# A change to a kernel

A Trainium2 kernel in raw Bass. Each change is traced through the code before it is run; then its result is given, and at the end why.

## The inputs

From the reference program:

~~~python
D_MODEL = 1024
BATCH = 1
SEQ = 1024
DEPTH = 1
HEAD_DIM = 64
DSA_HEADS = 8
IDX_HEADS = 8
IDX_DIM = 64
TOPK_MAX = 256
SWA_HEADS = 8
SWA_KV_HEADS = 2
WINDOW = 128
BLOCK = 128
MEM_TOKENS = 256
MEM_HEADS = 4
MEM_HEAD_DIM = D_MODEL // MEM_HEADS
D_MIX = (DSA_HEADS + SWA_HEADS) * HEAD_DIM
D_FF = 4 * D_MODEL
ROPE_THETA = 10000.0
LN_EPS = 1e-5
DEEPNORM_ALPHA = (2.0 * DEPTH) ** 0.25
DEEPNORM_BETA = (8.0 * DEPTH) ** -0.25
IN_SIZES = (DSA_HEADS * HEAD_DIM, HEAD_DIM, HEAD_DIM,
            IDX_HEADS * IDX_DIM, IDX_DIM, IDX_HEADS,
            SWA_HEADS * HEAD_DIM, SWA_KV_HEADS * HEAD_DIM, SWA_KV_HEADS * HEAD_DIM)
IN_COLS = sum(IN_SIZES)
kernel_name = "hymba_dsa_swa_sink_deepnorm_layer"
_drawn_inputs = setup_inputs
def setup_inputs(seed: int = 0) -> dict:
    key = jax.random.key(seed)
    ks = jax.random.split(key, 20)
    f32 = jnp.float32
    n = lambda k, shape, s: jax.random.normal(k, shape, f32) * s
    x = n(ks[0], (BATCH, SEQ, D_MODEL), 1.0)
    mem = n(ks[1], (BATCH, MEM_TOKENS, D_MODEL), 1.0)
    positions = jnp.broadcast_to(jnp.arange(SEQ, dtype=jnp.int32)[None, :], (BATCH, SEQ))
    return {
        "x": x,
        "mem": mem,
        "positions": positions,
        "w_in": n(ks[2], (DEPTH, D_MODEL, IN_COLS), D_MODEL ** -0.5),
        "b_in": n(ks[3], (DEPTH, IN_COLS), 0.01),
        "swa_sinks": n(ks[4], (DEPTH, SWA_HEADS), 0.5),
        "w_o": n(ks[5], (DEPTH, D_MIX, D_MODEL), D_MIX ** -0.5 * DEEPNORM_BETA),
        "ln1_g": 1.0 + n(ks[6], (DEPTH, D_MODEL), 0.02),
        "ln1_b": n(ks[7], (DEPTH, D_MODEL), 0.02),
        "wq_mem": n(ks[8], (DEPTH, D_MODEL, D_MODEL), D_MODEL ** -0.5),
        "wk_mem": n(ks[9], (DEPTH, D_MODEL, D_MODEL), D_MODEL ** -0.5),
        "wv_mem": n(ks[10], (DEPTH, D_MODEL, D_MODEL), D_MODEL ** -0.5),
        "wo_mem": n(ks[11], (DEPTH, D_MODEL, D_MODEL), D_MODEL ** -0.5 * DEEPNORM_BETA),
        "ln2_g": 1.0 + n(ks[12], (DEPTH, D_MODEL), 0.02),
        "ln2_b": n(ks[13], (DEPTH, D_MODEL), 0.02),
        "w_up": n(ks[14], (DEPTH, D_MODEL, D_FF), D_MODEL ** -0.5 * DEEPNORM_BETA),
        "w_down": n(ks[15], (DEPTH, D_FF, D_MODEL), D_FF ** -0.5 * DEEPNORM_BETA),
        "ln3_g": 1.0 + n(ks[16], (DEPTH, D_MODEL), 0.02),
        "ln3_b": n(ks[17], (DEPTH, D_MODEL), 0.02),
    }
def setup_inputs(seed=0):
    import zlib
    import numpy as np
    out = dict(_drawn_inputs(seed))
    spreads = {}
    factors = {'b_in': 8.0,
     'swa_sinks': 8.0,
     'ln1_g': 2.723,
     'ln1_b': 2.851,
     'ln2_g': 7.972,
     'ln2_b': 7.419,
     'ln3_g': 8.168,
     'ln3_b': 8.213}
    for name, (base, spread) in spreads.items():
        noise = np.random.default_rng([zlib.crc32(name.encode()), seed]).standard_normal(out[name].shape)
        drawn = base * np.exp(spread * noise) if base else spread * noise
        out[name] = __import__('jax').numpy.asarray(drawn.astype(out[name].dtype))
    for name, factor in factors.items():
        out[name] = (out[name] * factor).astype(out[name].dtype)
    return out
~~~

## The kernel

This version passes the check below. Parts that the changes do not touch are left out, as marked.

~~~python
import numpy as np
import concourse.bass as bass
from concourse import mybir
from concourse.alu_op_type import AluOpType as ALU
from contextlib import ExitStack
F32 = mybir.dt.float32
F32R = mybir.dt.float32r
I32 = mybir.dt.int32
U8 = mybir.dt.uint8
U16 = mybir.dt.uint16
BF16 = mybir.dt.bfloat16
ACT = mybir.ActivationFunctionType
AX = mybir.AxisListType
P = 128
SEQ = 1024
D = 1024
FF = 4096
HEAD = 64
HEADS = 8
MEM = 256
# ... lines 21 to 23 left out
NT = SEQ // P
NK = D // P
HALF = 512
ALPHA = 2.0 ** 0.25
LN_EPS = 1e-5
# ... lines 29 to 33 left out
V_COLS = HEADS + HEAD + 2 * HEAD
# ... lines 35 to 45 left out
UNITS = [(f, hf) for f in range(N_FF - 2) for hf in range(2)]
N_SINGLE = len(UNITS)
# ... lines 48 to 96 left out
BAND = 2 * P
# ... lines 98 to 108 left out
L_GEMM = L_ATT + ND
L_DOWN = L_GEMM + 3 * 2 * NT
# ... lines 111 to 188 left out
def build_layer(nc, a):
    def place(name, shape, dtype, kb):
        return nc.alloc_sbuf_tensor_at(name, shape, dtype, offset=base + int(kb * 1024))
    base = (nc.sbuf_base + 63) // 64 * 64
    ctx = ExitStack()
    with ctx:
        def sem(name):
            return ctx.enter_context(nc.semaphore(name))
# ... lines 197 to 204 left out
        h_buf = place("h_buf", [P, NT, D], F32, 48)
# ... lines 206 to 260 left out
        gamma = place("gamma", [P, D], F32, 192.5)
        beta = place("beta", [P, D], F32, 196.5)
# ... lines 263 to 280 left out
        inv_freq = place("inv_freq", [P, 1], F32, 207.625)
        eps = place("eps", [P, 1], F32, 207.65625)
        bn = [place(f"bn{s}", [P, 2, 6], F32, 205.5 + s / 16) for s in range(2)]
        mean_var = [place(f"mean_var{s}", [P, 2], F32, 205.625 + s / 32) for s in range(2)]
        std = [place(f"std{s}", [P, 1], F32, 205.6875 + s / 32) for s in range(2)]
        var_eps = place("var_eps", [P, 1], F32, 205.75)
        rstd0 = place("rstd0", [P, 1], F32, 205.78125)
# ... lines 288 to 293 stand in the diff
        mem_inv = place("mem_inv", [P, 2], F32, 206.09375)
        banks = ctx.enter_context(nc.psum_tensor("banks", [P, 8 * HALF], F32))
        ring_a = [banks[:, s * HALF:(s + 1) * HALF] for s in range(2)]
        ring_l = [banks[:, (1 + s) * 2 * HALF:(2 + s) * 2 * HALF] for s in range(2)]
        ring_t = [banks[:, (6 + s) * HALF:(7 + s) * HALF] for s in range(2)]
        ring_i = [banks[:, (1 + s) * 2 * HALF:(2 + s) * 2 * HALF] for s in range(3)]
        v_bank = [banks[:, s * HALF:(s + 1) * HALF] for s in range(8)]
        i_full, i_free = sems("i_full", 3), sems("i_free", 3)
        l_full, l_free = sems("l_full", 2), sems("l_free", 2)
# ... lines 303 to 307 left out
        def filled(eng, sem2, n):
            eng.wait_ge(sem2[n % 2], n // 2 + 1)
        def emptied(eng, sem2, n):
            eng.wait_ge(sem2[n % 2], n // 2 + 1)
        def chunk_used(eng, c):
# ... lines 313 to 316 left out
            filled(eng, a_full if ring == "A" else l_full, n)
# ... lines 318 to 322 left out
        def attended(eng, tile):
            if tile < N_BAND:
                eng.wait_ge(swa_multiplied, PAIRS * (tile + 1))
            else:
                filled(eng, a_full, A_ATT + tile - N_BAND)
        def normalised(eng, tile):
            if tile < N_BAND:
                eng.wait_ge(swa_free, tile + 1)
            else:
                emptied(eng, a_free, A_ATT + tile - N_BAND)
# ... lines 333 to 365 left out
        dve_step = sem("dve_step")
# ... lines 367 to 380 left out
        gb_in = sem("gb_in")
        bn_done = sem("bn_done")
        std_done = sem("std_done")
        ln_done = sem("ln_done")
        mem_bias_done = sem("mem_bias_done")
        mem_prob_done = sem("mem_prob_done")
        sq_done = sem("sq_done")
# ... lines 388 to 393 stand in the diff
        hidden_summed = sem("hidden_summed")
        hidden_rounded = sem("hidden_rounded")
        hidden_ready = sem("hidden_ready")
        seven_full = sem("seven_full")
        seven_added = sem("seven_added")
        qk_dram = nc.dram_tensor("qk_dram", [2, 14 * P, SEQ], F32, kind="Internal").ap()
        g_dram = nc.dram_tensor("g_dram", [NK, P, D], F32, kind="Internal").ap()
# ... lines 401 to 409 left out
        def v_piece(p):
            n = NK * V_COLS // PIECES
            return slice(p * n, (p + 1) * n)
# ... lines 413 to 437 left out
        def _(sp):
            def load_gb(n):
                sp.dma_start(gamma[:], a["gamma"][n].partition_broadcast(P)).then_inc(gb_in, 16)
                sp.dma_start(beta[:], a["beta"][n].partition_broadcast(P)).then_inc(gb_in, 16)
            def load_queries(j):
# ... lines 443 to 449 left out
                for s in range(2):
                    sp.wait_ge(qk_stored[s], 64 * (units // 2))
                if j >= 3:
# ... lines 453 to 455 left out
                    elif before < N_BAND:
                        sp.wait_ge(swa_scored, PAIRS * (before + 1))
# ... lines 458 to 476 left out
            sp.dma_start(raw[0][:, 0:columns_of(0)], source_of(0)).then_inc(raw_in[0], 16)
            for k in range(4):
                sp.dma_start(x_raw[k][:], a["x_t"][k]).then_inc(x_in[k], 16)
            sp.dma_start(pos_i[:], a["positions"].partition_broadcast(P)).then_inc(pos_in, 16)
            sp.dma_start(inv_freq[:], a["inv_freq"]).then_inc(pos_in, 16)
            for k in range(4, 6):
                sp.dma_start(x_raw[k][:], a["x_t"][k]).then_inc(x_in[k], 16)
            sp.dma_start(raw[1][:], source_of(1)).then_inc(raw_in[1], 16)
            for k in range(6, NK):
                sp.dma_start(x_raw[k][:], a["x_t"][k]).then_inc(x_in[k], 16)
            sp.dma_start(b_v[:], a["bias_v"].partition_broadcast(P)).then_inc(consts_in, 16)
            sp.dma_start(sinks[:], a["sinks"].partition_broadcast(P)).then_inc(consts_in, 16)
            for name, tile in CONSTS:
                sp.dma_start(tile[:], a[name]).then_inc(consts_in, 16)
            att_loaded = 3
            for c in range(2, C_MLP + 2):
                if c == C_DQ:
                    for s in range(2):
                        sp.wait_ge(qk_stored[s], 64)
# ... lines 496 to 504 left out
                if c == C_MEM:
                    indexed(sp, i_full, len(IDX) - 1)
                    sp.dma_start(mem_raw[:], a["mem_t"]).then_inc(mem_in, 16)
                    for j in range(3):
                        load_queries(NT - FIRST_TOPK_TILE + j)
                if c == C_MEM + 4:
                    sp.wait_ge(wide_counted, N_EARLY_COUNTS)
# ... lines 512 to 517 left out
                if c == C_MIX + 2:
                    chunk_used(sp, C_MIX - 1)
                    for s in range(2):
                        sp.wait_ge(stored[s], 16 * 4 * MEM_HEADS)
                    attended(sp, 2 * NT - 1)
                    load_gb(0)
                if c == C_U + 1:
                    sp.wait_ge(ln_done, NT)
                    load_gb(1)
                if c == 2:
                    sp.wait_ge(v_w_ready, PIECES)
                else:
                    sp.wait_ge(w_ready, PIECES * (c - 2))
# ... lines 531 to 533 left out
                sp.dma_start(dst, source_of(c)).then_inc(raw_in[c % 2], 16)
            def load_up(f):
                if f == 2:
                    chunk_used(sp, C_MLP - 1)
                else:
                    sp.wait_ge(w_ready, PIECES * (C_MLP + f - 1))
                sp.dma_start(raw_up[:], a["w_up"][f]).then_inc(raw_up_in, 16)
            def load_down(f):
                if f < 2:
                    sp.wait_ge(w_ready, PIECES * (C_MLP + f))
                else:
                    sp.wait_ge(seven_ready, number(f // 2 - 1, (2, 7)[f % 2]) + 1)
                sp.dma_start(raw[f % 2][:], a["w_down"][f]).then_inc(raw_in[f % 2], 16)
# ... lines 547 to 550 left out
            for p in range(1, N_PAIRS):
                load_up(2 * p + 2)
                load_down(2 * p)
                load_down(2 * p + 1)
                load_up(2 * p + 3)
            load_down(N_FF - 2)
# ... lines 557 to 566 stand in the diff
                for h in range(2):
                    pool.wait_ge(q_rounded, 2 * r + h + 1)
                    pool.tensor_tensor(roped[r % 2][h][:].bitcast(F32R), roped[r % 2][h][:],
                                       q_hi[h][:].bitcast(F32), ALU.subtract).then_inc(q_split_late, 1)
            split_before = {C_DQ: (6, 7), C_DQ + 1: (8, 9), C_MEM: (10, 11), C_MEM + 1: (12,), C_MEM + 2: (13,)}
            def split_weights(c, s, n, source):
                for p in range(PIECES):
                    col = slice(p * n // PIECES, (p + 1) * n // PIECES)
                    pool.tensor_scalar(w_hi[s][:, col], source[:, col], 1.0, 1.0, ALU.mult, ALU.mult)\
                        .then_inc(w_rounded, 1)
                for p in range(PIECES):
                    col = slice(p * n // PIECES, (p + 1) * n // PIECES)
                    pool.wait_ge(w_rounded, PIECES * (c - 1) + p + 1)
                    pool.tensor_tensor(w_lo[s][:, col], source[:, col], w_hi[s][:, col].bitcast(F32),
                                       ALU.subtract).then_inc(w_ready, 1)
# ... lines 582 to 594 left out
            def chain(ins):
                steps[0] += 1
                ins.then_inc(seven_step, 1)
                pool.wait_ge(seven_step, steps[0])
# ... lines 599 to 602 left out
            def form_weights(p, m):
# ... lines 604 to 613 left out
                if len(DOWN[m]) == 3:
                    chain(pool.tensor_tensor(seven_sum[s][:], source, down[DOWN[m][1]], DOWN[m][2]))
                    source = seven_sum[s][:]
                chain(pool.tensor_scalar(seven_hi[s][:], source, 1.0, 1.0, ALU.mult, ALU.mult))
                pool.tensor_tensor(seven_lo[s][:], source, seven_hi[s][:].bitcast(F32), ALU.subtract)\
# ... lines 619 to 629 left out
                form_weights(p, 4)
                split_up(2 * p + 3)
                form_weights(p, 1)
            form_weights(N_PAIRS - 1, 2)
            form_weights(N_PAIRS - 1, 7)
            for j in range(2):
# ... lines 636 to 641 stand in the diff
                for n, (lh, ll, rh, rl) in enumerate(parts):
                    pe.matmul(dst, lh, rh, start=(first and n == 0), stop=False)
                    pe.matmul(dst, lh, rl, start=False, stop=False)
                    last = pe.matmul(dst, ll, rh, start=False, stop=(final and n == len(parts) - 1))
                return last
            def parts_of(c, k):
                s, n = slot_of(c), columns_of(c)
                return [w[s][:, 0:n].rearrange("p (k n) -> p k n", k=k) for w in (w_hi, w_lo)]
            wh, wl = parts_of(C_V, NK)
            for k in range(NK):
# ... lines 652 to 654 left out
                for t in range(NT):
                    tok = slice(t * P, (t + 1) * P)
                    mm = exact(v_bank[t][:, 0:V_COLS], [(x_hi[:, k, tok], x_lo[:, k, tok], wh[:, k, :], wl[:, k, :])],
                               first=(k == 0), final=(k == NK - 1))
                    if k == NK - 1:
                        mm.then_inc(v_full, 1)
            def project(r, j):
# ... lines 662 to 668 left out
                col = slice(j * P, (j + 1) * P)
                tok = slice(hf * HALF, (hf + 1) * HALF)
                for k in range(NK):
                    mm = exact(ring_a[n % 2][:], [(wh[:, k, col], wl[:, k, col], x_hi[:, k, tok], x_lo[:, k, tok])],
                               first=(k == 0), final=(k == NK - 1))
                    if k == NK - 1:
                        mm.then_inc(a_full[n % 2], 1)
                    elif n == N_HALVES - 1 and k == NK // 2 - 1:
                        mm.then_inc(x_lo_used, 1)
# ... lines 678 to 683 left out
            def split_scores(dst, q, key, k0, width):
                for lo in range(0, width, HALF):
                    hi = min(lo + HALF, width)
                    pe.matmul(dst[:, lo:hi], q, key_hi[key][:, k0 + lo:k0 + hi], start=True, stop=False)
                    mm = pe.matmul(dst[:, lo:hi], q, key_lo[key][:, k0 + lo:k0 + hi], start=False, stop=True)
                return mm
# ... lines 690 to 700 left out
            def memory_product(use):
# ... lines 702 to 709 left out
                if what < 2:
                    wh, wl = parts_of(C_MEM + 4 * h + what, NK)
                    for j in range(2):
                        col = slice(j * P, (j + 1) * P)
                        mm = exact(dst[:, j * MEM:(j + 1) * MEM],
                                   [(wh[:, k, col], wl[:, k, col], mem_hi[:, k, :], mem_lo[:, k, :])
                                    for k in range(NK)])
                elif what < 6:
                    emptied(pe, a_free, n)
                    wh, wl = parts_of(C_MEM + 4 * h + 2, 2)
                    for j in range(2):
                        col = slice((2 * (what - 2) + j) * P, (2 * (what - 2) + j + 1) * P)
                        mm = exact(dst[:, j * MEM:(j + 1) * MEM],
                                   [(wh[:, k, col], wl[:, k, col], kv_hi[0][:, k, :], kv_lo[0][:, k, :])
                                    for k in range(2)])
                else:
                    emptied(pe, a_free, n + 1)
                    wh, wl = parts_of(C_MEM + 4 * h + 3, 2)
                    mt, half = divmod(what - 6, 2)
                    row = slice(mt * P, (mt + 1) * P)
                    col = slice(half * HALF, (half + 1) * HALF)
                    mm = exact(dst[:], [(kv_hi[1][:, k, row], kv_lo[1][:, k, row], wh[:, k, col], wl[:, k, col])
                                        for k in range(2)])
                mm.then_inc(a_full[m % 2], 1)
            def swa_scores(g):
# ... lines 735 to 747 left out
                for e in range(PAIR):
                    mm = split_scores(ring_s[g % 3][:, e * BAND:(e + 1) * BAND], q_tile[j % 3][:, h + e, :],
                                      key, k0 * P, nk * P)
                mm.then_inc(swa_scored, 1)
            def swa_turn(g):
# ... lines 753 to 756 left out
                for b in range(PAIR * nk):
                    e, j = divmod(b, nk)
                    mm = pe.transpose(ring_t[m % 2][:, b * P:(b + 1) * P],
                                      band_prob[g % 4][:, e * BAND + j * P:e * BAND + (j + 1) * P], ident[:])
                mm.then_inc(t_full[m % 2], 1)
            def swa_values(g):
# ... lines 763 to 768 left out
                for b in range(PAIR * nk):
                    e, j = divmod(b, nk)
                    mm = pe.matmul(swa_out[:, (h + e) * HEAD:(h + e + 1) * HEAD],
                                   band_prob_t[g % 4][:, b * P:(b + 1) * P],
                                   v_all[:, k0 + j, v0:v0 + HEAD], start=(j == 0), stop=(j == nk - 1))
                mm.then_inc(swa_multiplied, 1)
            def scores(d):
# ... lines 776 to 785 left out
                split_scores(ring_l[m % 2], q_tile[j % 3][:, h, :], 0, 0, nk * P).then_inc(l_full[m % 2], 1)
            def turn_probs(d):
                nk = DSA[d][0] + 1
                pe.wait_ge(prob_done, NS + d + 1)
                for g in range((nk + 3) // 4):
                    m = T_DSA[d] + g
                    freed(pe, t_free, m)
                    for j in range(4 * g, min(4 * g + 4, nk)):
                        mm = pe.transpose(ring_t[m % 2][:, (j % 4) * P:(j % 4 + 1) * P],
                                          prob[d % 2][:, j * P:(j + 1) * P], ident[:])
                    mm.then_inc(t_full[m % 2], 1)
            def times_values(d):
# ... lines 798 to 803 left out
                for j in range(i + 1):
                    mm = pe.matmul(ring_a[m % 2][:, h * HEAD:(h + 1) * HEAD], prob_t[d % 2][:, j * P:(j + 1) * P],
                                   v_all[:, j, HEADS:HEADS + HEAD], start=(j == 0), stop=(j == i))
                mm.then_inc(a_full[m % 2] if h == HEADS - 1 else pv_done, 1)
            def turn_tile(n, block_of):
                for g in range(2):
                    freed(pe, t_free, n + g)
                    for j in range(4):
                        mm = pe.transpose(ring_t[(n + g) % 2][:, j * P:(j + 1) * P],
                                          block_of(4 * g + j), ident[:])
                    mm.then_inc(t_full[(n + g) % 2], 1)
# ... lines 815 to 818 left out
            def turn_result(stage, t):
# ... lines 820 to 824 left out
                else:
                    pe.wait_ge(ln_done, (stage // 2) * NT + t + 1)
# ... lines 827 to 831 left out
            def product(g):
# ... lines 833 to 837 left out
                freed(pe, l_free, n)
                for kh in range(2):
                    wh, wl = parts_of(c + kh, 4)
                    mm = exact(ring_l[n % 2][:, 0:HALF],
# ... lines 842 to 844 left out
                mm.then_inc(l_full[n % 2], 1)
            def up(u, j):
# ... lines 847 to 854 left out
                col = slice(j * P, (j + 1) * P)
                tiles = slice(4 * hf, 4 * hf + 4)
# ... lines 857 to 862 left out
            def seventh(p, m):
# ... lines 864 to 867 left out
                if x == 0:
                    for g in (N_GEMM - 2, N_GEMM - 1):
                        emptied(pe, l_free, L_GEMM + g)
                for tt in range(4):
# ... lines 872 to 874 left out
                    tok = slice(tt * P, (tt + 1) * P)
# ... lines 876 to 878 left out
            def down_pair(u):
# ... lines 880 to 885 left out
                pe.wait_ge(hid_ready, 2 * (u - N_SINGLE) + 2)
                pe.wait_ge(seven_added, 4 * N_SEVEN)
                for tt in range(4):
                    n = L_DOWN + 4 * ((u - N_SINGLE) // 2) + tt
                    freed(pe, l_free, n)
                    tok = slice(tt * P, (tt + 1) * P)
                    for half in range(2):
                        col = slice(half * HALF, (half + 1) * HALF)
                        for v, (hh, hl, wh, wl) in enumerate(parts):
                            if tt == 0 and half == 0 and v == 1:
                                pe.wait_ge(hid_ready, 2 * (u - N_SINGLE) + 4)
# ... lines 897 to 902 stand in the diff
                if n < NS:
                    swa_scores(n)
                elif n < NS + ND:
                    scores(n - NS)
                uses = products_at(n)
                for use in uses[0:1]:
                    memory_product(use)
# ... lines 910 to 946 left out
            up(N_SINGLE, 0)
            seventh(N_PAIRS - 1, 1)
            up(N_SINGLE, 1)
            seventh(N_PAIRS - 1, 2)
            seventh(N_PAIRS - 1, 7)
            for u in (N_SINGLE, N_SINGLE + 2):
                up_pair(u + 1)
                if u == N_SINGLE:
# ... lines 955 to 957 left out
        def _(act):
            act.wait_ge(raw_in[0], 16)
            for p in range(PIECES):
                col = v_piece(p)
                act.activation(w_hi[0][:, col], raw[0][:, col], ACT.Copy).then_inc(v_w_rounded, 1)
            for k in range(NK):
                act.wait_ge(x_in[k], 16)
                act.activation(x_hi[:, k, :], x_raw[k][:], ACT.Copy).then_inc(x_hi_done, 1)
# ... lines 966 to 970 left out
            def round_roped(r, h):
# ... lines 972 to 975 left out
                act.activation(q_hi[h][:], roped[r % 2][h][:], ACT.Copy).then_inc(q_rounded, 1)
# ... lines 977 to 1018 left out
            def round_mem():
                act.wait_ge(mem_in, 16)
                act.wait_ge(x_lo_used, 1)
                act.activation(mem_hi[:], mem_raw[:], ACT.Copy).then_inc(mem_hi_done, 1)
# ... lines 1023 to 1034 left out
            def move_memory(use):
# ... lines 1036 to 1043 left out
                if what < 2:
                    if h:
                        filled(act, a_full, m - 10 + 4)
                    act.activation(kv_hi[what][:], ring_a[m % 2][:], ACT.Copy).then_inc(kv_hi_done, 1)
# ... lines 1048 to 1051 left out
                act.activation(stage_out[e % 2][:], ring_a[m % 2][:], ACT.Copy).then_inc(a_free[m % 2], 1)
# ... lines 1053 to 1057 left out
                else:
                    mt, half = divmod(what - 6, 2)
# ... lines 1060 to 1096 left out
            def move_probs(d):
# ... lines 1098 to 1102 left out
                for g in range((nk + 3) // 4):
# ... lines 1104 to 1106 left out
                    act.activation(prob_t[d % 2][:, g * HALF:g * HALF + w], ring_t[m % 2][:, 0:w],
                                   ACT.Copy).then_inc(t_free[m % 2], 1)
# ... lines 1109 to 1147 left out
            def root(n):
                act.wait_ge(bn_done, n + 1)
                act.activation(std[n % 2][:], mean_var[n % 2][:, 1:2], ACT.Sqrt, bias=eps[:])\
                    .then_inc(std_done, 1)
# ... lines 1152 to 1156 left out
            for g in range(N_GEMM):
                stage, ch, t = g // (2 * NT), g // NT % 2, g % NT
                if stage == 1:
# ... lines 1160 to 1169 left out
                    e.then_inc(l_free[n % 2], 1)
# ... lines 1171 to 1179 left out
            def rectify(q):
                filled(act, a_full, A_UP + q)
                if q >= 2 * N_SINGLE + 2:
                    act.wait_ge(hid_ready, q - 2 * N_SINGLE - 1)
# ... lines 1184 to 1189 left out
            def rectify_up(p, hf, odd, j):
                n = A_UP + 2 * (4 * p + 2 * odd + hf) + j
                filled(act, a_full, n)
# ... lines 1193 to 1195 left out
                elif odd and j == 0:
                    act.wait_ge(ln_done, 2 * NT)
                act.activation(hidden[hf, odd][:, j, :], ring_a[n % 2][:], ACT.Relu).then_inc(a_free[n % 2], 1)
            def round_seventh(p, m, halves=range(2)):
# ... lines 1200 to 1203 left out
                for j in halves:
# ... lines 1205 to 1209 left out
                    act.activation(hid_hi[x % 2][:, j, :], source, ACT.Copy).then_inc(hidden_rounded, 1)
# ... lines 1211 to 1232 left out
            for q in (2 * N_SINGLE, 2 * N_SINGLE + 1):
# ... lines 1234 to 1236 left out
            for q in (2 * N_SINGLE, 2 * N_SINGLE + 1):
                round_hidden(q)
            for q in (2 * N_SINGLE + 2, 2 * N_SINGLE + 3):
                rectify(q)
                round_hidden(q)
            u = N_SINGLE + 2
# ... lines 1243 to 1245 left out
                root(2 * NT + t)
            for q in (2 * u, 2 * u + 1):
                filled(act, l_full, L_DOWN + 3)
                round_hidden(q)
            for q in (2 * u + 2, 2 * u + 3):
                rectify(q)
# ... lines 1252 to 1257 stand in the diff
            def chain(ins):
                steps[0] += 1
                ins.then_inc(dve_step, 1)
                dve.wait_ge(dve_step, steps[0])
            def then(ins):
                steps[0] += 1
                ins.then_inc(dve_step, 1)
                return steps[0]
            def split_v_weights(p):
                col = v_piece(p)
                dve.wait_ge(v_w_rounded, p + 1)
                dve.tensor_tensor(w_lo[0][:, col], raw[0][:, col], w_hi[0][:, col].bitcast(F32), ALU.subtract)\
                    .then_inc(v_w_ready, 1)
            def split_x(k):
                dve.wait_ge(x_hi_done, k + 1)
                dve.tensor_tensor(x_lo[:, k, :], x_raw[k][:], x_hi[:, k, :].bitcast(F32), ALU.subtract)\
# ... lines 1274 to 1279 left out
            chain(dve.tensor_copy(turns[:], pos_i[:]))
            chain(dve.tensor_scalar(angle[:], turns[:], inv_freq[:], None, ALU.mult))
            split_x(5)
            chain(dve.tensor_scalar(turns[:], angle[:], 1.0 / TWO_PI, ROUND, ALU.mult, ALU.add))
            chain(dve.tensor_scalar(turns[:], turns[:], -ROUND, None, ALU.add))
            split_x(6)
            for part in (PI_A, PI_B):
                chain(dve.scalar_tensor_tensor(out=angle[:], in0=turns[:], scalar=-part, in1=angle[:],
                                               op0=ALU.mult, op1=ALU.add))
            split_x(7)
            chain(dve.scalar_tensor_tensor(out=angle[:], in0=turns[:], scalar=-PI_C, in1=angle[:],
                                           op0=ALU.mult, op1=ALU.add))
            dve.tensor_scalar(angle[:], angle[:], PI_DOWN, -PI_DOWN, ALU.min, ALU.max).then_inc(trig_steps, 1)
            dve.wait_ge(trig_steps, 1)
            chain(dve.tensor_scalar(turns[:], angle[:], -1.0, None, ALU.mult))
            chain(dve.tensor_tensor(turns[:], turns[:], angle[:], ALU.min))
            dve.tensor_scalar(turns[:], turns[:], float(np.pi / 2), None, ALU.add).then_inc(trig_steps, 1)
            chain(dve.memset(eps[:], LN_EPS))
            dve.wait_ge(x_lo_done, NK)
            dve.wait_ge(consts_in, 16 * N_CONSTS)
            for t in range(NT):
                dve.wait_ge(v_full, t + 1)
                dve.tensor_tensor(v_all[:, t, :], v_bank[t][:, 0:V_COLS], b_v[:], ALU.add).then_inc(v_done, 1)
            chain(dve.tensor_scalar(neg_sinks[:], sinks[:], -1.0, None, ALU.mult))
            dve.wait_ge(v_done, NT)
            chain(dve.tensor_scalar(v_all[:, :, 0:HEADS], v_all[:, :, 0:HEADS], IDX_SCALE, None, ALU.mult))
            def rope_first(r):
                n, s = A_ROPE + 2 * r, r % 2
                what, hf = ROPE[r][1:]
                tok = slice(hf * HALF, (hf + 1) * HALF)
# ... lines 1310 to 1314 left out
                filled(dve, a_full, n)
                src = ring_a[n % 2][:]
                then(dve.scalar_tensor_tensor(out=roped[s][0][:], in0=src, scalar=b, in1=cos[:, tok],
                                              op0=ALU.add, op1=ALU.mult))
                dve.scalar_tensor_tensor(out=roped[s][1][:], in0=src, scalar=b, in1=sin[:, tok],
                                         op0=ALU.add, op1=ALU.mult).then_inc(a_free[n % 2], 1)
            def rope_second(r):
# ... lines 1322 to 1330 left out
                c1 = then(dve.scalar_tensor_tensor(out=turned, in0=src, scalar=b, in1=sin[:, tok],
                                                   op0=ALU.add, op1=ALU.mult))
                dve.wait_ge(dve_step, c1)
# ... lines 1334 to 1337 left out
                dve.scalar_tensor_tensor(out=turned, in0=src, scalar=b, in1=cos[:, tok],
                                         op0=ALU.add, op1=ALU.mult).then_inc(a_free[n % 2], 1)
                emptied(dve, a_free, n)
                dve.tensor_tensor(roped[s][1][:], roped[s][1][:], turned, ALU.add).then_inc(rope_done, 1)
# ... lines 1342 to 1362 left out
            def index_sum(n):
# ... lines 1364 to 1369 left out
                else:
                    indexed(dve, i_free, n - 1)
                    dve.scalar_tensor_tensor(out=score[i][:], in0=src, scalar=w, in1=score[i][:],
                                             op0=ALU.mult, op1=ALU.add).then_inc(i_free[n % 3], 1)
# ... lines 1374 to 1391 left out
            def tally(c, compare, limit, start):
                if len(written) >= 2:
                    dve.wait_ge(dve_step, written[-2])
# ... lines 1395 to 1400 left out
            def prepare(c):
# ... lines 1402 to 1404 left out
                dve.wait_ge(dve_step, written[-1])
# ... lines 1406 to 1409 left out
                dve.wait_ge(dve_step, signed)
                flipped = then(dve.tensor_scalar(score[i][:], score[i][:], sign[:, col], None, ALU.mult))
                dve.wait_ge(dve_step, ranked)
                if c < EARLY:
                    then(dve.memset(trial[:, col], 1 << TOP_BIT))
                    dve.wait_ge(dve_step, steps[0])
# ... lines 1416 to 1419 left out
                dve.wait_ge(dve_step, offsets)
                dve.wait_ge(dve_step, flipped)
                dve.memset(trial[:, col], SIGN_BIT + (1 << TOP_BIT)).then_inc(trial_ready, 1)
            def select_keys():
                def narrow_tally(c):
                    dve.wait_ge(dve_step, set_at[c])
                    return tally(c, ALU.is_ge, trial[:, c:c + 1].bitcast(F32), minus_rank[:, c:c + 1]), written[-1]
                def bisect(n, bits):
                    for k in bits:
# ... lines 1429 to 1431 left out
                        dve.wait_ge(dve_step, counted)
                        found_at = [then(find_refused(c, k, 0.0)) for c in range(n)]
                        for c in range(n):
                            dve.wait_ge(dve_step, found_at[c])
# ... lines 1436 to 1441 left out
                def finish_narrow(cols):
                    for c in cols:
                        dve.wait_ge(dve_step, set_at[c])
# ... lines 1445 to 1447 left out
                def finish(c):
# ... lines 1449 to 1455 left out
                    dve.wait_ge(dve_step, written[-1])
# ... lines 1457 to 1477 left out
                dve.wait_ge(dve_step, set_at[EARLY])
# ... lines 1479 to 1485 left out
                dve.wait_ge(dve_step, written[-1])
# ... lines 1487 to 1496 left out
            def set_counted(q):
# ... lines 1498 to 1502 left out
                def apply():
                    dve.wait_ge(dve_step, at[0])
# ... lines 1505 to 1533 left out
            def move_place():
                dve.wait_ge(qk_stored[0], 32 * len(ROPE))
                dve.wait_ge(dve_step, steps[0])
                place_now[0] = 1
            def split_memory(use):
                h, kv = divmod(use, 10)
                if kv < 2:
                    m = A_MEM + use
                    dve.wait_ge(kv_hi_done, 2 * h + kv + 1)
                    dve.tensor_tensor(kv_lo[kv][:], ring_a[m % 2][:], kv_hi[kv][:].bitcast(F32),
                                      ALU.subtract).then_inc(a_free[m % 2], 1)
            def swa_mask_logits(g):
# ... lines 1546 to 1553 left out
                for e in range(PAIR):
# ... lines 1555 to 1557 left out
                    ins = dve.tensor_tensor_reduce(band_logit[g % 4][:, part], ring_s[g % 3][:, part], mask,
                                                   -SCALE, start, ALU.add, ALU.min, neg_max[:, col])
                ins.then_inc(swa_masked, 1)
            def mask_logits(d):
# ... lines 1562 to 1571 left out
                dve.tensor_tensor_reduce(logit[d % 2][:, 0:width], ring_l[m % 2][:, 0:width], score[i][:],
                                         -SCALE, 3.0e38, ALU.add, ALU.min, neg_max[:, col])\
                    .then_inc(l_free[m % 2], 1)
            def add_sinks(tile):
# ... lines 1576 to 1578 left out
                dve.tensor_tensor(sink_exp[:], neg_max[:, tile * HEADS:(tile + 1) * HEADS], sinks[:],
                                  ALU.add).then_inc(sink_sum, 1)
# ... lines 1581 to 1646 left out
            def moments(n, t):
                for half in range(2):
                    c = then(dve.bn_stats(bn[n % 2][:, half, :], h_buf[:, t, half * HALF:(half + 1) * HALF]))
                dve.wait_ge(dve_step, c)
                dve.bn_aggr(mean_var[n % 2][:], bn[n % 2][:]).then_inc(bn_done, 1)
            def norm(n, t):
                dve.wait_ge(bn_done, n + 1)
                if n:
                    dve.wait_ge(ln_done, n)
                c1 = then(dve.tensor_scalar(var_eps[:], mean_var[n % 2][:, 1:2], LN_EPS, None, ALU.add))
                dve.wait_ge(gb_in, 32 * (n // NT + 1))
                dve.wait_ge(std_done, n + 1)
                c2 = then(dve.reciprocal(rstd0[:], std[n % 2][:]))
                c3 = then(dve.scalar_tensor_tensor(out=h_buf[:, t, :], in0=h_buf[:, t, :],
                                                   scalar=mean_var[n % 2][:, 0:1], in1=gamma[:],
                                                   op0=ALU.subtract, op1=ALU.mult))
                dve.wait_ge(dve_step, max(c1, c2))
                chain(dve.scalar_tensor_tensor(out=newton[:], in0=rstd0[:], scalar=rstd0[:], in1=var_eps[:],
                                               op0=ALU.mult, op1=ALU.mult))
                chain(dve.tensor_scalar(newton2[:], newton[:], -0.5, 1.5, ALU.mult, ALU.add))
                chain(dve.tensor_tensor(rstd[:], newton2[:], rstd0[:], ALU.mult))
                dve.scalar_tensor_tensor(out=h_buf[:, t, :], in0=h_buf[:, t, :], scalar=rstd[:],
                                         in1=beta[:], op0=ALU.mult, op1=ALU.add).then_inc(ln_done, 1)
# ... lines 1670 to 1681 left out
            for g in range(N_GEMM + 2):
# ... lines 1683 to 1687 left out
                if stage == 0:
                    dve.wait_ge(x_res_in[g % 2], 16 * (g // 2 + 1))
                    dve.scalar_tensor_tensor(out=h_buf[:, t, col], in0=x_res[g % 2][:], scalar=ALPHA,
                                             in1=ring_l[n % 2][:, 0:HALF], op0=ALU.mult, op1=ALU.add)\
                        .then_inc(l_free[n % 2], 1)
# ... lines 1693 to 1700 left out
                elif stage == 2:
                    dve.wait_ge(ln_done, t + 1)
                    dve.scalar_tensor_tensor(out=h_buf[:, t, col], in0=h_buf[:, t, col], scalar=ALPHA,
                                             in1=ring_l[n % 2][:, 0:HALF], op0=ALU.mult, op1=ALU.add)\
                        .then_inc(l_free[n % 2], 1)
# ... lines 1706 to 1724 left out
            def split_hidden(q):
                dve.wait_ge(hid_hi_done, q - 2 * N_SINGLE + 1)
# ... lines 1727 to 1740 left out
            def low_hidden(p, m, halves=range(2)):
                x = number(p, m)
                for j in halves:
# ... lines 1744 to 1747 left out
                    dve.tensor_tensor(hid_lo[x % 2][:, j, :], source, hid_hi[x % 2][:, j, :].bitcast(F32),
                                      ALU.subtract).then_inc(hidden_ready, 1)
            def add_seventh(p, m, tiles=range(4)):
                x = number(p, m)
                for tt in tiles:
                    g = 4 * x + tt
                    dve.wait_ge(seven_full, g + 1)
                    for hf, ch, way in RESULT[m]:
                        out = h_buf[:, 4 * hf + tt, ch * HALF:(ch + 1) * HALF]
                        y = last_writer(x, hf, ch)
                        if y is None:
                            dve.wait_ge(ln_done, NT + 4 * hf + tt + 1)
                            ins = dve.scalar_tensor_tensor(out=out, in0=out, scalar=ALPHA, in1=ring_m[g % 6][:],
                                                           op0=ALU.mult, op1=ALU.add if way > 0 else ALU.subtract)
                        else:
                            dve.wait_ge(seven_added, 4 * y + tt + 1)
                            ins = dve.tensor_tensor(out, out, ring_m[g % 6][:], ALU.add if way > 0 else ALU.subtract)
                    ins.then_inc(seven_added, 1)
# ... lines 1766 to 1808 left out
            for q in (2 * N_SINGLE, 2 * N_SINGLE + 1):
# ... lines 1810 to 1813 left out
            for q in (2 * N_SINGLE, 2 * N_SINGLE + 1):
                split_hidden(q)
            def add_down(n, t):
                filled(dve, l_full, n)
                dve.wait_ge(seven_added, 4 * N_SEVEN)
                dve.tensor_tensor(h_buf[:, t, :], h_buf[:, t, :], ring_l[n % 2][:], ALU.add)\
                    .then_inc(l_free[n % 2], 1)
            for u in (N_SINGLE, N_SINGLE + 2):
                for q in (2 * u + 2, 2 * u + 3):
                    square(q)
                    split_hidden(q)
# ... lines 1825 to 1830 stand in the diff
                    add_down(n, t)
                    emptied(dve, l_free, n)
                    moments(2 * NT + t, t)
                    if u == N_SINGLE and tt == 3:
                        for q in (2 * u + 4, 2 * u + 5):
# ... lines 1836 to 1842 stand in the diff
def k_tiles(w):
    return np.ascontiguousarray(w.reshape(-1, P, w.shape[1]).transpose(1, 0, 2))
def lay_out(x, mem, positions, w_in, b_in, swa_sinks, w_o, ln1_g, ln1_b, wq_mem, wk_mem, wv_mem, wo_mem,
            ln2_g, ln2_b, w_up, w_down, ln3_g, ln3_b):
    g = {}
    g["x"] = x[0].reshape(NT, P, D)
# ... lines 1849 to 1875 left out
    g["gamma"] = np.stack([ln1_g[0], ln2_g[0], ln3_g[0]])
    g["beta"] = np.stack([ln1_b[0], ln2_b[0], ln3_b[0]])
# ... lines 1878 to 1898 left out
~~~

## The check

Each version is built for the chip and then run in the instruction-level simulator with its race detector on. The run must end, and the outputs must be finite and agree with the reference within bounds. A version can fail by a data race, a semaphore race, a deadlock, NaN or inf, wrong values, a read of memory that it has not written, or a refusal by the build. The simulator fills memory that was never written with NaN and refuses most reads of bytes that still belong to an earlier tile.

## Change 1, to the kernel above

~~~diff
--- before.py
+++ after.py
@@ -288,6 +288,7 @@
         newton = place("newton", [P, 1], F32, 205.8125)
         newton2 = place("newton2", [P, 1], F32, 205.84375)
         rstd = place("rstd", [P, 1], F32, 205.875)
+        last_rstd = [place(f"last_rstd{s}", [P, 1], F32, 206.125 + s / 32) for s in range(2)]
         mem_max = [place(f"mem_max{s}", [P, 2], F32, 205.90625 + s / 32) for s in range(2)]
         mem_bias = [place(f"mem_bias{s}", [P, 2], F32, 205.96875 + s / 32) for s in range(2)]
         mem_sum = [place(f"mem_sum{s}", [P, 2], F32, 206.03125 + s / 32) for s in range(2)]
@@ -388,6 +389,10 @@
         hid_hi_done = sem("hid_hi_done")
         hid_ready = sem("hid_ready")
         out_done = sem("out_done")
+        half_down = sem("half_down")
+        last_rstd_done = sem("last_rstd_done")
+        last_scaled = sem("last_scaled")
+        last_shifted = sem("last_shifted")
         raw_up_in = sem("raw_up_in")
         seven_step = sem("seven_step")
         seven_ready = sem("seven_ready")
@@ -557,10 +562,17 @@
             load_down(N_FF - 1)
             sp.wait_ge(hidden_ready, 2 * N_SEVEN)
             load_gb(2)
-            for t in range(NT):
-                sp.wait_ge(ln_done, 2 * NT + t + 1)
+            for t in range(NT - 1):
+                if t < 4:
+                    sp.wait_ge(ln_done, 2 * NT + t + 1)
+                else:
+                    sp.wait_ge(last_shifted, 2 * (t - 3))
                 sp.dma_start(a["out"][t], h_buf[:, t, :]).then_inc(out_done, 16)
-            sp.wait_ge(out_done, 16 * NT)
+            for half in range(2):
+                col = slice(half * HALF, (half + 1) * HALF)
+                sp.wait_ge(ln_done, 2 * NT + 5 + half)
+                sp.dma_start(a["out"][NT - 1][:, col], h_buf[:, NT - 1, col]).then_inc(out_done, 16)
+            sp.wait_ge(out_done, 16 * (NT + 1))
         @block.gpsimd
         def _(pool):
             def split_roped(r):
@@ -636,6 +648,12 @@
                 pool.wait_ge(raw_in[j], 16 * ((C_MLP + 2) // 2 + 1 + N_PAIRS))
                 multiplied_seven(pool, N_SEVEN - 1)
                 split_weights(C_LAST + j, 2 + j, CHUNK, raw[j])
+            for t in range(4, NT - 1):
+                pool.wait_ge(last_scaled, t - 3)
+                for half in range(2):
+                    col = slice(half * HALF, (half + 1) * HALF)
+                    pool.tensor_tensor(h_buf[:, t, col], h_buf[:, t, col], beta[:, col], ALU.add)\
+                        .then_inc(last_shifted, 1)
         @block.tensor
         def _(pe):
             def exact(dst, parts, first=True, final=True):
@@ -897,6 +915,8 @@
                             mm = exact(ring_l[n % 2][:, col],
                                        [(hh[:, j, tok], hl[:, j, tok], wh[:, j, col], wl[:, j, col])
                                         for j in range(2)], first=(v == 0), final=(v == 1))
+                        if half == 0 and u > N_SINGLE:
+                            mm.then_inc(half_down, 1)
                     mm.then_inc(l_full[n % 2], 1)
             project_pairs(0, len(ROPE))
             for n in range(NS + ND + 3):
@@ -1252,6 +1272,10 @@
                 round_hidden(q)
             for t in range(4, NT):
                 root(2 * NT + t)
+                if t < NT - 1:
+                    act.wait_ge(last_rstd_done, t - 3)
+                    act.activation(h_buf[:, t, :], h_buf[:, t, :], ACT.Copy, scale=last_rstd[t % 2][:])\
+                        .then_inc(last_scaled, 1)
         @block.vector
         def _(dve):
             steps = [0]
@@ -1825,6 +1849,8 @@
                 if u == N_SINGLE:
                     for q in (2 * u + 4, 2 * u + 5):
                         square(q)
+                if u > N_SINGLE:
+                    break
                 for tt in range(4):
                     t = 2 * (u - N_SINGLE) + tt
                     n = L_DOWN + t
@@ -1836,7 +1862,51 @@
                             split_hidden(q)
                     if t:
                         norm(2 * NT + t - 1, t - 1)
-            norm(3 * NT - 1, NT - 1)
+            norm(2 * NT + 3, 3)
+            def add_half(t, half):
+                n, col = L_DOWN + t, slice(half * HALF, (half + 1) * HALF)
+                if half == 0:
+                    dve.wait_ge(half_down, t - 3)
+                else:
+                    filled(dve, l_full, n)
+                ins = dve.tensor_tensor(h_buf[:, t, col], h_buf[:, t, col], ring_l[n % 2][:, col], ALU.add)
+                added = then(ins)
+                dve.wait_ge(dve_step, added)
+                return then(dve.bn_stats(bn[t % 2][:, half, :], h_buf[:, t, col]))
+            def last_norm(t):
+                s = t % 2
+                dve.wait_ge(bn_done, 2 * NT + t + 1)
+                if t >= 6:
+                    dve.wait_ge(last_scaled, t - 5)
+                c1 = then(dve.tensor_scalar(var_eps[:], mean_var[s][:, 1:2], LN_EPS, None, ALU.add))
+                dve.wait_ge(std_done, 2 * NT + t + 1)
+                c2 = then(dve.reciprocal(rstd0[:], std[s][:]))
+                c3 = then(dve.scalar_tensor_tensor(out=h_buf[:, t, :], in0=h_buf[:, t, :],
+                                                   scalar=mean_var[s][:, 0:1], in1=gamma[:],
+                                                   op0=ALU.subtract, op1=ALU.mult))
+                dve.wait_ge(dve_step, max(c1, c2))
+                chain(dve.scalar_tensor_tensor(out=newton[:], in0=rstd0[:], scalar=rstd0[:], in1=var_eps[:],
+                                               op0=ALU.mult, op1=ALU.mult))
+                chain(dve.tensor_scalar(newton2[:], newton[:], -0.5, 1.5, ALU.mult, ALU.add))
+                dve.wait_ge(dve_step, c3)
+                if t < NT - 1:
+                    dve.tensor_tensor(last_rstd[s][:], newton2[:], rstd0[:], ALU.mult).then_inc(last_rstd_done, 1)
+                    dve.wait_ge(last_rstd_done, t - 3)
+                    return
+                chain(dve.tensor_tensor(last_rstd[s][:], newton2[:], rstd0[:], ALU.mult))
+                for half in range(2):
+                    col = slice(half * HALF, (half + 1) * HALF)
+                    dve.scalar_tensor_tensor(out=h_buf[:, t, col], in0=h_buf[:, t, col], scalar=last_rstd[s][:],
+                                             in1=beta[:, col], op0=ALU.mult, op1=ALU.add).then_inc(ln_done, 1)
+            dve.wait_ge(ln_done, 2 * NT + 4)
+            for t in range(4, NT):
+                add_half(t, 0)
+                if t > 4:
+                    last_norm(t - 1)
+                c = add_half(t, 1)
+                dve.wait_ge(dve_step, c)
+                dve.bn_aggr(mean_var[t % 2][:], bn[t % 2][:]).then_inc(bn_done, 1)
+            last_norm(NT - 1)
 INPUTS = ("x", "x_t", "mem_t", "positions", "w_v", "w_k", "w_iq", "w_dq", "w_sq", "bias_qk", "bias_v", "sinks",
           "wk_mem", "wv_mem", "wq_mem", "wo_mem", "w_o", "w_up", "w_down", "gamma", "beta",
           "ident", "swa_mask", "causal", "inv_freq")
~~~

### Trace

1. The hunks in order.
 - `last_rstd`: two `[P,1]` F32 tiles at 206.125 and 206.15625 KiB.
 - Four new semaphores: `half_down`, `last_rstd_done`, `last_scaled`, `last_shifted`.
 - SP tail: tiles 0..3 are stored on `ln_done`, 4..6 on `last_shifted`, and tile 7 in two halves on `ln_done`; the final wait is 16 * 9.
 - Pool tail: adds `beta` to `h_buf` tiles 4..6, in halves, counting `last_shifted`.
 - PE `down_pair`: increments `half_down` after half 0 of the second pair.
 - ACT tail: scales tiles 4..6 by `last_rstd`, counting `last_scaled`.
 - DVE: `break` before the `tt` loop for the second pair, which removes `add_down`, `emptied` and `moments` there.
 - DVE tail: `norm(2 * NT + 3, 3)`, then `add_half`, `last_norm` and a loop over t = 4..7. These touch `ring_l`, `h_buf`, `bn`, `mean_var`, `std`, `rstd0`, `newton`, `newton2` and `var_eps`.

2. Space and overlap of `last_rstd`. `mem_inv` is 8 bytes at 206.09375, so it ends at about 206.102, below 206.125. The second new tile ends at about 206.160. Lines 263 to 280 are left out and may place something between there and `inv_freq` at 207.625; the printed neighbours are clear.

3. `half_down`. With u = N_SINGLE + 2 the condition `u > N_SINGLE` holds for tt = 0..3, so up to four increments come, each on the last matmul of half 0 (v = 1, stop set). `add_half(t, 0)` waits for `t - 3`, which is 1, 2, 3, 4 for t = 4..7. One engine increments and the count matches. The increment sits on the matmul itself, which the Trainium skill's PSUM page requires of a completion signal.

4. Do DVE and PE meet in a bank? `ring_l[s]` spans columns (1+s)*1024 to (2+s)*1024, two 2 KiB banks. Half 0 is the first bank and half 1 the second. While DVE adds half 0 of tile t, PE writes half 1 of the same slot in the other bank, or the other slot. Half 1 is read after `filled(dve, l_full, n)`. No collision for the tile in hand; slot reuse depends on the release count, taken next.

5. Who releases the `ring_l` slots in the second pair? PE runs, per tt, `n = L_DOWN + 4 * ((u - N_SINGLE) // 2) + tt` and `freed(pe, l_free, n)`. There n is L_DOWN+4, +5, +6, +7, and `ring_l` has two slots, so +6 reuses the slot of +4, and +7 that of +5. Before the change the release was in `add_down`: `.then_inc(l_free[n % 2], 1)`. With `if u > N_SINGLE: break`, `add_down` runs only for L_DOWN+0..+3. Its replacement is `ins = dve.tensor_tensor(h_buf..., ring_l[n % 2][:, col], ALU.add)` followed by `added = then(ins)`. `then` does `ins.then_inc(dve_step, 1)` only. Neither `add_half` nor the loop that calls it names `l_free`.

6. Values. `emptied` shows the count: use n is released when `sem2[n % 2]` reaches `n // 2 + 1`. The body of `freed` is in lines left out; as the guard of a two-slot ring its job is to require that use n − 2 is released, which is `emptied` of n − 2, a value of `n // 2`.
 - tt = 0, n = L_DOWN+4: needs the release of L_DOWN+2, done by `add_down` in the first pair. Passes.
 - tt = 1, n = L_DOWN+5: needs L_DOWN+3, also by `add_down`. Passes.
 - tt = 2, n = L_DOWN+6: needs L_DOWN+4. Its reader is `add_half(4, ...)`, which raises only `dve_step`. The semaphore stays one short.
 
 Could another engine raise it? ACT's printed release is `e.then_inc(l_free[n % 2], 1)` inside the `N_GEMM` loop, which belongs to uses before L_DOWN. ACT's late lines hold `filled(act, l_full, L_DOWN + 3)`, a wait only. No printed line supplies the missing increment.

7. What follows on the other queues. PE stops before the first matmul of tile 6, so `half_down` stays at 2. DVE completes tiles 4 and 5: `add_half(4,0)` waits 1, `add_half(4,1)` waits `l_full` of +4, then `add_half(5,0)`, `last_norm(4)`, `add_half(5,1)`. It then enters `add_half(6, 0)` and waits for `half_down` to reach 3. PE waits on DVE's release, DVE on PE's tile 6. ACT performs `root` for tile 5 and waits on `last_rstd_done` at 2, which is in `last_norm(5)`, behind DVE's blocked wait. Pool waits for `last_scaled` at 2, SP for `last_shifted` at 4. Nothing can move.

8. Is something met earlier, in the DVE tail? `norm(2 * NT + 3, 3)` supplies what the next loop trip would have issued, and its `gb_in` wait at 96 covers `gamma` and `beta` for all later users. `dve.wait_ge(ln_done, 2 * NT + 4)` closes reuse of `newton` and `rstd0`. `bn[0]` at t = 4 was last read by the aggregate of tile 2, whose `bn_done` was waited for in `norm`. `mean_var[0]` written at t = 4 was last read by the norm of tile 2, complete before the `ln_done` wait. The `bn_aggr` at t waits on the second `bn_stats` through `c`, and the first precedes it with `added` of half 1 in between; the count on `dve_step` reaches c only with the earlier increments included.

9. ACT and Pool for tile 4. `dve.wait_ge(dve_step, c3)` precedes the `last_rstd` write, so ACT's `last_rstd_done` wait covers both `h_buf` after `c3` and the scale operand. A `[128,1]` pointer scale is allowed on ScalarE by the ScalarE page of the Trainium skill. Pool starts on `last_scaled`, reads only SBUF, and its halves are disjoint. The store of tile 4 waits for both halves with `2 * (t - 3)` = 2. `last_rstd[0]` would be rewritten at t = 6 behind `last_scaled` at 1. These all hold.

10. SP tail. `ln_done` at 2*NT+5 and +6 is raised only by the final tile's two halves, both on DVE, and tiles 4..6 no longer raise it. The total of nine stores matches `16 * (NT + 1)`. Consistent, though tile 7 is never reached.

11. Weighing. The fault is the lost `l_free` release in the second down pair, met on every schedule at tt = 2, before any wrong output can form. If the left-out `freed` were looser than its role, the same omission would let PE overwrite a slot still being read, a race instead; that is much less likely, since the passing ring relied on that guard. The forecast is a hang of PE on `l_free` against DVE on `half_down`.

Verdict before the run: it deadlocks (chance of passing: 3 in 100).

### Result

The version deadlocked.

~~~text
DeadlockException: Deadlock detected!
simulate(): machine quiescent with 55 timeline(s) still parked — deadlock:
  core 0 I-10537: parked on SemWait { wait: SyncWait { sync_type: semaphore, id: 108, ant_name: Some("l_free0"), wait_mode: sem_ge_imm, wait_value: Some(51), wait_reg: None }, receive_overhead_ns: 29 }
  core 0 I-10554
~~~

## Trying a fix

Steps 5 and 6 found this fault. `l_free0` at 51 matches `n // 2` for the even use `L_DOWN + 6`, with `L_DOWN` likely 96; use `L_DOWN + 4` never releases. The message is cut after I-10554. The half 1 add must release, since both halves are then read.

~~~diff
--- before.py
+++ after.py
@@ -1871,6 +1871,10 @@
                     filled(dve, l_full, n)
                 ins = dve.tensor_tensor(h_buf[:, t, col], h_buf[:, t, col], ring_l[n % 2][:, col], ALU.add)
-                added = then(ins)
-                dve.wait_ge(dve_step, added)
+                if half == 0:
+                    added = then(ins)
+                    dve.wait_ge(dve_step, added)
+                else:
+                    ins.then_inc(l_free[n % 2], 1)
+                    emptied(dve, l_free, n)
                 return then(dve.bn_stats(bn[t % 2][:, half, :], h_buf[:, t, col]))
             def last_norm(t):
~~~

Each second-pair use now gives one `l_free` increment, after the half 0 add was waited for, so PE may refill both banks. `emptied` orders the half 1 add before `bn_stats`, as the old `add_down` path did, and each instruction keeps one increment. The count `c` still covers both `bn_stats`. Tiles 6 and 7 now run for the first time, so a hidden race in their tail is the remaining, smaller risk. Chance of passing: 88 in 100.

The patched version passed the check.

The run confirms that the missing `l_free` release stopped the kernel and that the later waits of tiles 6 and 7 are met; the patched version was not run on a chip. The patch cures the fault and keeps the split in halves. It gives up nothing of the change: the half 1 add was already waited for before its `bn_stats`. `L_DOWN` likely 96 and the value `n // 2` rest on left-out lines.

## Why change 1 failed

A slot of a two-slot ring may be refilled only after its last read is done, which this kernel counts on `l_free`, and a wait needs its increments. The rule comes from the code's `freed` and `emptied` guards. Before the change `.then_inc(l_free[n % 2], 1)` in `add_down` supplied the count. The hang page of the Trainium skill lists unsatisfiable semaphore waits as a cause of kernel hangs, so a chip would hang too (not run).

The trace in hindsight. The forecast before the first run was right: steps 5 and 6 decide the case, and they hold. Step 6 inferred the body of `freed`, which is left out; the result shows that the guard blocks, so the race considered in step 11 is not what happened. Step 2 left open whether lines 263 to 280 place something under `last_rstd`; the patched version keeps those tiles and passed, which shows only that no overlap there does harm in the simulator's run. The queue states of step 7 fit the code, but of their waits the shortened message shows only the one on `l_free0`.

To carry over. When a consumer of a double-buffered PSUM ring is replaced by one that works in halves, check that the new last reader, or an instruction ordered after it, still increments the ring's free semaphore, and count the releases up to the first reuse of each slot.
